# First phase: PSUM ring of the input transposes and the source of the attention-norm multiply on the vector engine

A Trainium2 kernel in raw Bass, reviewed for correctness before it was run.

## The reference

~~~python
import math, functools
import jax, jax.numpy as jnp
from jax import lax
import numpy as np
D_MODEL = 2048
BATCH = 1
SEQ = 256
DEPTH = 1
DEC_BATCH = 8
DEC_SEQ = 4
PAST_LEN = 1024
PAGE_SIZE = 128
A_HEADS = 8
A_DQK = 128
A_DV = 256
A_QK_W = A_HEADS * A_DQK
A_V_W = A_HEADS * A_DV
A_CHUNK = 64
GATE_CAP = 15.0
B_HEADS = 16
B_Q_LORA = 512
B_KV_LORA = 512
B_NOPE = 128
B_ROPE = 64
B_QK = B_NOPE + B_ROPE
B_V = 128
ROPE_THETA = 10000.0
Q_BLOCK = 128
ATTN_SCALE = B_QK ** -0.5
D_FF = 5632
CONV_W = 3
EPS = 1e-6
IN_SPLITS = (A_QK_W, A_QK_W, A_V_W, A_V_W, A_HEADS, A_HEADS, B_Q_LORA, B_KV_LORA, B_ROPE, D_MODEL, D_MODEL)
D_IN = sum(IN_SPLITS)
kernel_name = 'hybrid_mlstm_mla_convffn_step'
def rmsnorm(x, g):
    x32 = x.astype(jnp.float32)
    r = lax.rsqrt(jnp.mean(x32 * x32, axis=-1, keepdims=True) + EPS)
    return (x32 * r * g.astype(jnp.float32)).astype(x.dtype)
def soft_cap(x):
    return GATE_CAP * jnp.tanh(x / GATE_CAP)
def rope(x, pos):
    half = x.shape[-1] // 2
    freqs = ROPE_THETA ** (-jnp.arange(half, dtype=jnp.float32) / half)
    ang = pos.astype(jnp.float32)[..., None] * freqs
    cos = jnp.cos(ang).astype(x.dtype)
    sin = jnp.sin(ang).astype(x.dtype)
    x1, x2 = x[..., :half], x[..., half:]
    return jnp.concatenate([x1 * cos - x2 * sin, x2 * cos + x1 * sin], axis=-1)
def qk_norm(x_nope, x_rope, g_nope, g_rope):
    x = jnp.concatenate([x_nope, x_rope], axis=-1)
    return rmsnorm(x, jnp.concatenate([g_nope, g_rope, g_rope]))
def split_cols(z):
    parts = []
    off = 0
    for w in IN_SPLITS:
        parts.append(z[..., off:off + w])
        off += w
    return parts
def project_in(x, pos, g_attn_norm, w_in, b_gates, g_q_a, w_uq, g_qk_nope_q, g_qk_rope_q, g_kv_a):
    b, s, _ = x.shape
    xn = rmsnorm(x, g_attn_norm)
    z = jnp.einsum('bsd,de->bse', xn, w_in)
    qa, ka, va, oa, ia, fa, cq, ckv, kr, gate_a, gate_b = split_cols(z)
    q_a = qa.reshape(b, s, A_HEADS, A_DQK)
    k_a = ka.reshape(b, s, A_HEADS, A_DQK) * (A_DQK ** -0.5)
    v_a = va.reshape(b, s, A_HEADS, A_DV)
    i_pre = ia + b_gates[:A_HEADS]
    f_pre = fa + b_gates[A_HEADS:]
    q_b = jnp.einsum('bsc,che->bshe', rmsnorm(cq, g_q_a), w_uq)
    q_b = qk_norm(q_b[..., :B_NOPE], rope(q_b[..., B_NOPE:], pos[:, None]), g_qk_nope_q, g_qk_rope_q)
    c_kv = rmsnorm(ckv, g_kv_a)
    k_rope = rope(kr, pos)
    return q_a, k_a, v_a, i_pre, f_pre, oa, q_b, c_kv, k_rope, gate_a, gate_b
def mlstm_chunkwise(q, k, v, log_i, log_f, C0, n0, m0, chunk):
    bsz, nh, s, _ = q.shape
    nc = s // chunk
    def chunks(t):
        return jnp.moveaxis(t.reshape(t.shape[:2] + (nc, chunk) + t.shape[3:]), 2, 0)
    causal = jnp.tril(jnp.ones((chunk, chunk), dtype=bool))
    def step(carry, xc):
        C, n, m = carry
        qc, kc, vc, li, lf = xc
        bcum = jnp.cumsum(lf, axis=-1)
        log_w = bcum[..., :, None] - bcum[..., None, :] + li[..., None, :]
        log_w = jnp.where(causal, log_w, -jnp.inf)
        log_state = bcum + m[..., None]
        m_row = jnp.maximum(log_state, jnp.max(log_w, axis=-1))
        w = jnp.exp(log_w - m_row[..., None])
        w_state = jnp.exp(log_state - m_row)
        sc = jnp.einsum('bhld,bhsd->bhls', qc, kc) * w
        num = jnp.einsum('bhls,bhsv->bhlv', sc, vc) + w_state[..., None] * jnp.einsum('bhld,bhdv->bhlv', qc, C)
        den = jnp.sum(sc, axis=-1) + w_state * jnp.einsum('bhld,bhd->bhl', qc, n)
        h = num / jnp.maximum(jnp.abs(den), jnp.exp(-m_row))[..., None]
        b_last = bcum[..., -1]
        log_k = b_last[..., None] - bcum + li
        m_new = jnp.maximum(b_last + m, jnp.max(log_k, axis=-1))
        wk = jnp.exp(log_k - m_new[..., None])
        decay = jnp.exp(b_last + m - m_new)
        kw = kc * wk[..., None]
        C_new = decay[..., None, None] * C + jnp.einsum('bhsd,bhsv->bhdv', kw, vc)
        n_new = decay[..., None] * n + jnp.sum(kw, axis=2)
        return (C_new, n_new, m_new), h
    (C, n, m), h = lax.scan(step, (C0, n0, m0), tuple(chunks(t) for t in (q, k, v, log_i, log_f)))
    h = jnp.moveaxis(h, 0, 2).reshape(bsz, nh, s, v.shape[-1])
    return h, C, n, m
def mlstm_branch(q, k, v, i_pre, f_pre, o_pre, C0, n0, m0, g_out):
    b, s, nh, _ = q.shape
    f32 = jnp.float32
    tr = lambda t: jnp.swapaxes(t, 1, 2).astype(f32)
    log_i = soft_cap(i_pre.astype(f32))
    log_f = jax.nn.log_sigmoid(soft_cap(f_pre.astype(f32)))
    hid, C, n, m = mlstm_chunkwise(tr(q), tr(k), tr(v), tr(log_i), tr(log_f),
                                   C0.astype(f32), n0.astype(f32), m0.astype(f32), math.gcd(s, A_CHUNK))
    hid = jnp.swapaxes(hid, 1, 2)
    hid = rmsnorm(hid, g_out.reshape(nh, A_DV)).reshape(b, s, nh * A_DV).astype(o_pre.dtype)
    return hid * jax.nn.sigmoid(o_pre), C, n, m
def mla_keys(c_kv, k_rope, w_uk, g_kn, g_kr):
    k_nope = jnp.einsum('...sc,chd->...shd', c_kv, w_uk)
    k_r = jnp.broadcast_to(k_rope[..., None, :], k_nope.shape[:-1] + (B_ROPE,))
    return qk_norm(k_nope, k_r, g_kn, g_kr)
def mla_attend(q, k, c_kv, mask, w_uv):
    s = jnp.einsum('bqhe,bkhe->bhqk', q, k).astype(jnp.float32) * ATTN_SCALE
    s = jnp.where(mask, s, -jnp.inf)
    p = jax.nn.softmax(s, axis=-1).astype(c_kv.dtype)
    o_lat = jnp.einsum('bhqk,bkc->bqhc', p, c_kv)
    return jnp.einsum('bqhc,chv->bqhv', o_lat, w_uv)
def mla_prompt(q, c_kv, k_rope, w_uk, w_uv, g_kn, g_kr):
    b, s = q.shape[:2]
    k = mla_keys(c_kv, k_rope, w_uk, g_kn, g_kr)
    qb = math.gcd(s, Q_BLOCK)
    k_pos = jnp.arange(s)
    def block(i):
        start = i * qb
        q_blk = lax.dynamic_slice_in_dim(q, start, qb, axis=1)
        mask = k_pos[None, :] <= (start + jnp.arange(qb))[:, None]
        return mla_attend(q_blk, k, c_kv, mask, w_uv)
    o = lax.map(block, jnp.arange(s // qb))
    return jnp.moveaxis(o, 0, 1).reshape(b, s, B_HEADS * B_V)
def mla_sample(q, c_kv_new, k_rope_new, cache_kv_latent, cache_k_rope, page_table, layer, w_uk, w_uv, g_kn, g_kr):
    bd, s = q.shape[:2]
    past = page_table.shape[1] * cache_kv_latent.shape[2]
    k_pos = jnp.arange(past + s)
    q_pos = past + jnp.arange(s)
    mask = k_pos[None, :] <= q_pos[:, None]
    def one(args):
        pt, q_seq, c_new, r_new = args
        lat = jnp.concatenate([cache_kv_latent[layer, pt].reshape(past, B_KV_LORA).astype(c_new.dtype), c_new], axis=0)
        kr = jnp.concatenate([cache_k_rope[layer, pt].reshape(past, B_ROPE).astype(r_new.dtype), r_new], axis=0)
        k = mla_keys(lat, kr, w_uk, g_kn, g_kr)
        return mla_attend(q_seq[None], k[None], lat[None], mask, w_uv)[0]
    o = lax.map(one, (page_table, q, c_kv_new, k_rope_new))
    return o.reshape(bd, s, B_HEADS * B_V)
def conv_ffn(x, prev, w_up, w_conv, b_conv, w_down):
    s = x.shape[1]
    u = jnp.einsum('bsd,df->bsf', x, w_up)
    ext = jnp.concatenate([prev.astype(u.dtype), u], axis=1)
    c = b_conv + sum(ext[:, j:j + s] * w_conv[j] for j in range(CONV_W))
    gate, val = c[..., :D_FF], c[..., D_FF:]
    out = jnp.einsum('bsf,fd->bsd', jax.nn.silu(gate) * val, w_down)
    return out, ext[:, ext.shape[1] - (CONV_W - 1):]
def layer(x, pos, C0, n0, m0, conv0, attend, g_attn_norm, w_in, b_gates, g_q_a, w_uq, g_qk_nope_q, g_qk_rope_q,
          g_kv_a, g_mlstm_out, w_branch_a, w_branch_b, w_out, g_ffn_norm, w_up, w_conv, b_conv, w_down):
    q_a, k_a, v_a, i_pre, f_pre, o_pre, q_b, c_kv, k_rope, gate_a, gate_b = project_in(
        x, pos, g_attn_norm, w_in, b_gates, g_q_a, w_uq, g_qk_nope_q, g_qk_rope_q, g_kv_a)
    h_a, C, n, m = mlstm_branch(q_a, k_a, v_a, i_pre, f_pre, o_pre, C0, n0, m0, g_mlstm_out)
    h_b = attend(q_b, c_kv, k_rope)
    merged = jax.nn.sigmoid(gate_a) * (h_a @ w_branch_a) + jax.nn.sigmoid(gate_b) * (h_b @ w_branch_b)
    x = x + merged @ w_out
    f, conv_new = conv_ffn(rmsnorm(x, g_ffn_norm), conv0, w_up, w_conv, b_conv, w_down)
    return x + f, (c_kv, k_rope, C, n, m, conv_new)
def setup_inputs(seed: int = 0) -> dict:
    key = jax.random.key(seed)
    ks = jax.random.split(key, 40)
    f32 = jnp.float32
    n_pages = PAST_LEN // PAGE_SIZE
    n_used = DEC_BATCH * n_pages
    n_pool = n_used + (n_used + 3) // 4
    nrm = lambda k, shape, s=1.0: s * jax.random.normal(k, shape, f32)
    gain = lambda k, shape: 1.0 + 0.05 * jax.random.normal(k, shape, f32)
    b_gates = jnp.concatenate([nrm(ks[10], (DEPTH, A_HEADS), 0.01), 3.0 + nrm(ks[11], (DEPTH, A_HEADS), 0.5)], axis=-1)
    page_table = jax.random.permutation(ks[9], n_pool)[:n_used].reshape(DEC_BATCH, n_pages).astype(jnp.int32)
    return {
        'x_prompt': nrm(ks[0], (BATCH, SEQ, D_MODEL)),
        'x_sample': nrm(ks[1], (DEC_BATCH, DEC_SEQ, D_MODEL)),
        'cache_kv_latent': nrm(ks[2], (DEPTH, n_pool, PAGE_SIZE, B_KV_LORA)),
        'cache_k_rope': nrm(ks[3], (DEPTH, n_pool, PAGE_SIZE, B_ROPE)),
        'state_mlstm_C': nrm(ks[4], (DEPTH, DEC_BATCH, A_HEADS, A_DQK, A_DV), 0.2),
        'state_mlstm_n': nrm(ks[5], (DEPTH, DEC_BATCH, A_HEADS, A_DQK), 0.2),
        'state_mlstm_m': jax.random.uniform(ks[6], (DEPTH, DEC_BATCH, A_HEADS), f32, 0.0, 3.0),
        'state_conv': nrm(ks[7], (DEPTH, DEC_BATCH, CONV_W - 1, 2 * D_FF)),
        'page_table': page_table,
        'g_attn_norm': gain(ks[12], (DEPTH, D_MODEL)),
        'w_in': nrm(ks[13], (DEPTH, D_MODEL, D_IN), D_MODEL ** -0.5),
        'b_gates': b_gates,
        'g_q_a': gain(ks[14], (DEPTH, B_Q_LORA)),
        'w_uq': nrm(ks[15], (DEPTH, B_Q_LORA, B_HEADS, B_QK), B_Q_LORA ** -0.5),
        'g_qk_nope_q': gain(ks[16], (DEPTH, B_NOPE)),
        'g_qk_rope_q': gain(ks[17], (DEPTH, B_ROPE // 2)),
        'g_kv_a': gain(ks[18], (DEPTH, B_KV_LORA)),
        'w_uk': nrm(ks[19], (DEPTH, B_KV_LORA, B_HEADS, B_NOPE), B_KV_LORA ** -0.5),
        'w_uv': nrm(ks[20], (DEPTH, B_KV_LORA, B_HEADS, B_V), B_KV_LORA ** -0.5),
        'g_qk_nope_k': gain(ks[21], (DEPTH, B_NOPE)),
        'g_qk_rope_k': gain(ks[22], (DEPTH, B_ROPE // 2)),
        'g_mlstm_out': gain(ks[23], (DEPTH, A_V_W)),
        'w_branch_a': nrm(ks[24], (DEPTH, A_V_W, D_MODEL), A_V_W ** -0.5),
        'w_branch_b': nrm(ks[25], (DEPTH, B_HEADS * B_V, D_MODEL), (B_HEADS * B_V) ** -0.5),
        'w_out': nrm(ks[26], (DEPTH, D_MODEL, D_MODEL), D_MODEL ** -0.5),
        'g_ffn_norm': gain(ks[27], (DEPTH, D_MODEL)),
        'w_up': nrm(ks[28], (DEPTH, D_MODEL, 2 * D_FF), D_MODEL ** -0.5),
        'w_conv': nrm(ks[29], (DEPTH, CONV_W, 2 * D_FF), CONV_W ** -0.5),
        'b_conv': nrm(ks[30], (DEPTH, 2 * D_FF), 0.01),
        'w_down': nrm(ks[31], (DEPTH, D_FF, D_MODEL), D_FF ** -0.5),
    }
def reference(x_prompt, x_sample, cache_kv_latent, cache_k_rope, state_mlstm_C, state_mlstm_n, state_mlstm_m,
              state_conv, page_table, g_attn_norm, w_in, b_gates, g_q_a, w_uq, g_qk_nope_q, g_qk_rope_q, g_kv_a,
              w_uk, w_uv, g_qk_nope_k, g_qk_rope_k, g_mlstm_out, w_branch_a, w_branch_b, w_out, g_ffn_norm,
              w_up, w_conv, b_conv, w_down):
    f32 = jnp.float32
    bp, s_p, _ = x_prompt.shape
    s_s = x_sample.shape[1]
    past = page_table.shape[1] * cache_kv_latent.shape[2]
    pos_p = jnp.arange(s_p, dtype=jnp.int32)
    pos_s = past + jnp.arange(s_s, dtype=jnp.int32)
    hp, hs = x_prompt, x_sample
    new_p, new_s = [], []
    for l in range(DEPTH):
        wl = (g_attn_norm[l], w_in[l], b_gates[l], g_q_a[l], w_uq[l], g_qk_nope_q[l], g_qk_rope_q[l], g_kv_a[l],
              g_mlstm_out[l], w_branch_a[l], w_branch_b[l], w_out[l], g_ffn_norm[l], w_up[l], w_conv[l], b_conv[l],
              w_down[l])
        attend_p = functools.partial(mla_prompt, w_uk=w_uk[l], w_uv=w_uv[l], g_kn=g_qk_nope_k[l], g_kr=g_qk_rope_k[l])
        attend_s = functools.partial(mla_sample, cache_kv_latent=cache_kv_latent, cache_k_rope=cache_k_rope,
                                     page_table=page_table, layer=l, w_uk=w_uk[l], w_uv=w_uv[l],
                                     g_kn=g_qk_nope_k[l], g_kr=g_qk_rope_k[l])
        C0 = jnp.zeros((bp, A_HEADS, A_DQK, A_DV), f32)
        n0 = jnp.zeros((bp, A_HEADS, A_DQK), f32)
        m0 = jnp.zeros((bp, A_HEADS), f32)
        conv0 = jnp.zeros((bp, CONV_W - 1, 2 * D_FF), x_prompt.dtype)
        hp, st_p = layer(hp, pos_p, C0, n0, m0, conv0, attend_p, *wl)
        hs, st_s = layer(hs, pos_s, state_mlstm_C[l], state_mlstm_n[l], state_mlstm_m[l], state_conv[l], attend_s, *wl)
        new_p.append(st_p)
        new_s.append(st_s)
    dts = (cache_kv_latent.dtype, cache_k_rope.dtype, state_mlstm_C.dtype, state_mlstm_n.dtype,
           state_mlstm_m.dtype, state_conv.dtype)
    stk = lambda lst, i: jnp.stack([st[i] for st in lst], axis=0).astype(dts[i])
    kv_latent_p, k_rope_p, mlstm_C_p, mlstm_n_p, mlstm_m_p, conv_p = [stk(new_p, i) for i in range(6)]
    kv_latent_s, k_rope_s, mlstm_C_s, mlstm_n_s, mlstm_m_s, conv_s = [stk(new_s, i) for i in range(6)]
    return (hp, hs, kv_latent_p, k_rope_p, mlstm_C_p, mlstm_n_p, mlstm_m_p, conv_p,
            kv_latent_s, k_rope_s, mlstm_C_s, mlstm_n_s, mlstm_m_s, conv_s)
_drawn_inputs = setup_inputs
def setup_inputs(seed=0):
    import zlib
    import numpy as np
    out = dict(_drawn_inputs(seed))
    spreads = {}
    factors = {'cache_k_rope': 3.895,
     'g_q_a': 8.0,
     'g_qk_nope_q': 8.0,
     'g_qk_rope_q': 8.0,
     'g_qk_nope_k': 8.0,
     'g_qk_rope_k': 8.0,
     'g_mlstm_out': 3.666,
     'b_conv': 7.969}
    for name, (base, spread) in spreads.items():
        noise = np.random.default_rng([zlib.crc32(name.encode()), seed]).standard_normal(out[name].shape)
        drawn = base * np.exp(spread * noise) if base else spread * noise
        out[name] = __import__('jax').numpy.asarray(drawn.astype(out[name].dtype))
    for name, factor in factors.items():
        out[name] = (out[name] * factor).astype(out[name].dtype)
    return out
~~~

## The kernel before

This version passed the check below.

Parts that the change does not touch are left out, as marked.

~~~python
from contextlib import ExitStack
import math
import numpy as np
import concourse.bass as bass
from concourse import mybir
F32 = mybir.dt.float32
F32R = mybir.dt.float32r
I32 = mybir.dt.int32
ALU = mybir.AluOpType
ACT = mybir.ActivationFunctionType
AX = mybir.AxisListType
P = 128
D = 2048
KC = D // P
S_P, NB, S_S = 256, 8, 4
N_S = NB * S_S
T = S_P + N_S
TILES = [(0, 128), (128, 128), (256, 32)]
PAST, PAGE = 1024, 128
NPG = PAST // PAGE
NPOOL = 80
AH, DQK, DV = 8, 128, 256
BH, QL, KVL, NOPE, ROPE, BV = 16, 512, 512, 128, 64, 128
LC = KVL // P
BQK = NOPE + ROPE
SCALE = BQK ** -0.5
CAP = 15.0
FF = 5632
FC = FF // P
CW = 3
EPS = 1e-6
NEG = -1e30
O_Q, O_K, O_V, O_O = 0, 1024, 2048, 4096
O_I, O_CQ, O_CKV, O_KR, O_GA, O_GB = 6144, 6160, 6672, 7184, 7248, 9296
GRP = FC // 2
KD = GRP // 2
# ... lines 37 to 124 left out
def build(nc, A, O):
    ctx = ExitStack()
    def sb(stack, name, shape, dt=F32):
        return stack.enter_context(nc.sbuf_tensor(name, shape, dt))
    def lasting(name):
        return ctx.enter_context(nc.semaphore(name))
    phase_sems = []
    def sem(name):
        phase_sems.append(nc.alloc_semaphore(name=name))
# ... lines 134 to 139 left out
    NID = 2 * P + 1
    table_dram = nc.inline_tensor(table, "shape_tables").ap()
    table2_dram = nc.inline_tensor(table2, "turn_tables").ap()
    xT_dram = nc.dram_tensor("xT_scratch", (P, KC, T), F32, kind="Internal").ap()
    hb_dram = nc.dram_tensor("hb_scratch", (P, BH, T), F32, kind="Internal").ap()
    xnH_dram = nc.dram_tensor("xnH_scratch", (P, KC, T), F32, kind="Internal").ap()
    nm_dram = nc.dram_tensor("nm_scratch", (AH, T), F32, kind="Internal").ap()
    xnL_dram = nc.dram_tensor("xnL_scratch", (P, KC, T), F32, kind="Internal").ap()
    with ctx:
        bank = [ctx.enter_context(nc.psum_tensor(f"bank{i}", [P, 512], F32)) for i in range(8)]
        cst = sb(ctx, "cst", [P, table.shape[1]])
        vec = sb(ctx, "vec", [P, 60])
        gate_tok = sb(ctx, "gate_tok", [P, 3, 2 * AH])
        stage = sb(ctx, "stage", [P, 4, KC * P])
        XB, WB = 4 * KC * T, 8 * KC * P
# ... lines 155 to 158 left out
        ARENA = nc.sbuf_base - 2 * XB - 2 * WB
# ... lines 160 to 177 left out
        G_ATTN, G_FFN, G_ML, G_QA, G_KVA, G_NQ, G_NK, G_RQ, G_RK = 0, 16, 32, 48, 52, 56, 57, 58, 59
# ... lines 179 to 203 left out
        def split_hi(act, n, width=P, kc=KC):
# ... lines 205 to 208 left out
            act.activation(h, a, ACT.Copy).then_inc(w_hi, 1)
        def split_lo(dve, n, width=P, kc=KC):
            need(dve, w_hi, n.of(1, 1))
            a = stage[:, n.mod(4), :].rearrange("p (k m) -> p k m", m=P)[:, 0:kc, 0:width]
# ... lines 213 to 256 left out
        class Norm:
# ... lines 258 to 283 left out
            def vector(self, dve):
# ... lines 285 to 287 left out
                for c in range(self.n):
# ... lines 289 to 292 left out
                    else:
                        dst = self.src[:, c, :]
                    dve.scalar_tensor_tensor(dst, self.src[:, c, :], vec[:, self.gain + c:self.gain + c + 1], self.buf["r"][:],
                                             ALU.mult, ALU.mult).then_inc(nm["y"], 1)
                    if self.H is not None and c >= 1:
# ... lines 298 to 313 left out
        GW = 2 * BQK
        QCH, KCH, VCH = 0, BH // 2, BH // 2 + 4
        HB = BH // 2
        W0 = ROPE + 2 * AH
        h2 = ROPE // 2
        with ExitStack() as heads:
# ... lines 320 to 328 left out
            KT = arena("KT", [P, BH, S_P], XB)
# ... lines 330 to 336 left out
            rw = sb(heads, "rw", [P, 3 * P])
            rb = sb(heads, "rb", [P, T])
            ssx = sb(heads, "ssx", [P, 3])
            rc = sb(heads, "rc", [P, T])
# ... lines 341 to 345 left out
            sums = sb(heads, "sums_p", [P, 4, 2])
            t2_, s_sb = rb, rc[:, 0:S_P]
            x_tok = x_reg[:].rearrange("p (t d) -> p t d", t=3)
            qT = x_reg[:, 0:BH * T].rearrange("p (h t) -> p h t", h=BH)
            sqq = x_reg[:, BH * T:BH * T + 4 * T].rearrange("p (s t) -> p s t", s=4)
            xT = xT_reg[:].rearrange("p (k t) -> p k t", k=KC)
            qr = xT_reg[:, 0:HB * T].rearrange("p (h t) -> p h t", h=HB)
            sqk = xT_reg[:, HB * T:HB * T + 4 * T].rearrange("p (s t) -> p s t", s=4)
            sqr = xT_reg[:, (HB + 4) * T:(HB + 6) * T].rearrange("p (s t) -> p s t", s=2)
            smp = xT_reg[:, (HB + 6) * T:(HB + 6) * T + BH * N_S].rearrange("p (h s) -> p h s", h=BH)
            cqH, cqL = (qlat[:].rearrange("p k b o h s -> p (k b o h s)")[:, i * LC * T:(i + 1) * LC * T].rearrange("p (k t) -> p k t", k=LC) for i in range(2))
            yx = c_tok[:].rearrange("p t c -> p (t c)")[:, 0:4 * T].rearrange("p (k t) -> p k t", k=4)
            sqc = c_tok[:].rearrange("p t c -> p (t c)")[:, 0:LC * T].rearrange("p (k t) -> p k t", k=LC)
            uk2 = arena("uk2", [P, KVL], XB + BH * S_P * 4)
# ... lines 360 to 376 left out
            x_in = [sem(f"x_in{t}") for t in range(3)]
            x_t, x_cp, x_one, x_ss, x_rt, x_rc, x_rw, x_rb, x_re, x_y, x_H, x_L = (
                sem("x_" + x) for x in ("t", "cp", "one", "ss", "rt", "rc", "rw", "rb", "re", "y", "H", "L"))
            xT_out, xH_out, xL_out = sem("xT_out"), sem("xH_out"), sem("xL_out")
            c_land = [sem(f"c_land{s}") for s in range(4)]
# ... lines 382 to 403 left out
            PAIRS = BH // 2
            def uq_part(which, p):
                return ws[which][:, (p + 1) % 2, 0:LC * GW].rearrange("p (k m) -> p k m", k=LC)
            with nc.Block() as blk:
                @blk.sync
                def _(sp):
                    sp.dma_start(cst[:, 0:NID], table_dram[:, 0:NID]).then_inc(id_in, 16)
                    sp.dma_start(x_tok[0:N_S, 2, :], A["x_sample"].rearrange("b s d -> (b s) d")).then_inc(x_in[2], 16)
                    for t in range(2):
                        sp.dma_start(x_tok[:, t, :], A["x_prompt"][0, t * P:(t + 1) * P]).then_inc(x_in[t], 16)
                    sp.wait_ge(rows_zero, 1)
                    for name, r0, nr in (("g_attn_norm", G_ATTN, 16), ("g_ffn_norm", G_FFN, 16), ("g_mlstm_out", G_ML, 16),
                                         ("g_q_a", G_QA, 4), ("g_kv_a", G_KVA, 4), ("g_qk_nope_q", G_NQ, 1), ("g_qk_nope_k", G_NK, 1)):
                        sp.dma_start(rows[r0:r0 + nr, :], A[name][0].rearrange("(c p) -> c p", p=P)).then_inc(rows_in, 16)
# ... lines 418 to 442 left out
                        else:
                            sp.wait_ge(v_mm, 2 * (i - VCH) + 2)
                    def chunk(i):
                        if i < 4:
                            sp.wait_ge(w_lo, N0 + i - 3)
                        else:
                            read(i - 4)
                        view, c0, width = ((uq_v, i * GW, GW) if i < KCH else (uk_v, (i - KCH) * 512, 512) if i < VCH else
                                           (uv_v, (i - VCH) * 512, 512))
                        sp.dma_start(chunk_of(i, width), view[:, :, c0:c0 + width]).then_inc(c_land[slot_of(i)], 16)
                    chunk(0)
                    chunk(1)
                    sp.wait_ge(x_cp, KC)
                    sp.dma_start(xT_dram, xT).then_inc(xT_out, 16)
                    for i in range(2, 6):
                        chunk(i)
                    sp.wait_ge(x_L, KC)
                    sp.dma_start(xnL_dram, xnL[:].bitcast(F32)).then_inc(xL_out, 16)
                    chunk(6)
                    sp.wait_ge(x_H, KC)
                    sp.dma_start(xnH_dram, xnH[:].bitcast(F32)).then_inc(xH_out, 16)
                    for i in range(7, VCH):
                        chunk(i)
                    sp.wait_ge(kg_r, 2)
                    store(sp, kr_p, krr[:, 0:2, :])
                    store(sp, kr_s, krr[0:N_S, 2, :])
                    sp.wait_ge(ct_ev, 3)
                    store(sp, kv_p, c_tok[:, 0:2, :])
                    store(sp, kv_s, c_tok[0:N_S, 2, :])
                    for i in range(VCH, VCH + 4):
                        chunk(i)
                    def uk_again(g):
                        read(VCH + g)
                        sp.dma_start(chunk_of(VCH + g, 512), uk_v[:, :, g * 512:(g + 1) * 512]).then_inc(uk_land[g], 16)
                    def out(p):
                        sp.wait_ge(e_oev, 2 * p + 2)
                        sp.dma_start(hb_dram[:, 2 * p:2 * p + 2, 0:S_P], ho[:, p % 2]).then_inc(e_st[p % 2], 16)
                    uk_again(0)
                    uk_again(1)
                    for p in range(PAIRS):
                        out(p)
                        if p == 2:
                            uk_again(2)
                        if p == 4:
                            uk_again(3)
                @blk.tensor
                def _(pe):
                    pe.wait_ge(id_in, 16)
                    for t in (2, 0, 1):
                        pe.wait_ge(x_in[t], 16)
                    def turn_x(c):
                        need(pe, x_cp, c - 2)
                        for t, (t0, n) in enumerate(TILES):
                            tr = pe.transpose(bank[4 + c % 3][:, t0:t0 + n], x_tok[0:n, t, c * P:(c + 1) * P], ident[0:n, 0:n])
                        tr.then_inc(x_t, 1)
                    for c in range(3):
                        turn_x(c)
                    pe.wait_ge(rows_in, 16 * 15)
                    pe.transpose(bank[3][:, 0:60], rows[:], ident[0:60, 0:60]).then_inc(vec_t, 1)
                    pe.wait_ge(x_rw, 1)
                    for t, (t0, n) in enumerate(TILES):
                        mm = pe.matmul(bank[7][:, t0:t0 + n], rw[0:n, t * P:(t + 1) * P], ident[0:n, 0:n], start=True, stop=True)
                    mm.then_inc(x_rb, 1)
                    def half(n, k):
                        out_ = bank[n][:, 0:T]
                        w_ = ws["hi"][:, n, k * P:(k + 1) * P]
                        pe.matmul(out_, w_, xnH[:, k, :], start=k == 0, stop=False)
                        pe.matmul(out_, w_, xnL[:, k, :], start=False, stop=False)
                    for c in range(3, 7):
                        turn_x(c)
                    for k in range(0, KC, 2):
                        for c in range(k, k + 2):
                            pe.wait_ge(x_L, c + 1)
                            for n in range(2):
                                if c == 0:
                                    pe.wait_ge(w_hi, n + 1)
                                half(n, c)
                        for c in range(k + 7, min(k + 9, KC)):
                            turn_x(c)
                    for n in range(2):
                        pe.wait_ge(w_lo, n + 1)
                        for k in range(KC):
                            mm = pe.matmul(bank[n][:, 0:T], ws["lo"][:, n, k * P:(k + 1) * P], xnH[:, k, :], start=False, stop=k == KC - 1)
                        mm.then_inc(w_done, 1)
                    def latent_sums(i, b):
                        for c in range(LC):
                            pe.wait_ge(z_free[c], i + 1)
                            mm = pe.matmul(b[:, 0:T], ones, sqc[:, c, :], start=c == 0, stop=c == LC - 1)
                        mm.then_inc(a_sum, 1)
                    pe.wait_ge(vec_in, 1)
                    for n in range(2, 9):
                        block(pe, At(n), At(n), lambda k: xnH[:, k, :], lambda k: xnL[:, k, :], width=W0 if n == 8 else P)
                        if n == 4:
                            pe.wait_ge(x_re, 1)
                            latent_sums(0, bank[7])
                    def queries(p):
                        w_, wl = uq_part("hi", p), uq_part("lo", p)
                        pe.wait_ge(uq_hi, p + 1)
                        pe.wait_ge(uq_lo, p + 1)
                        def product(out, w, wl):
                            for k in range(LC):
                                pe.matmul(out, w(k), cqH[:, k, :], start=k == 0, stop=False)
                                pe.matmul(out, w(k), cqL[:, k, :], start=False, stop=False)
                                mm = pe.matmul(out, wl(k), cqH[:, k, :], start=False, stop=k == LC - 1)
                            return mm
# ... lines 548 to 578 left out
                    def ra(p):
                        return y[:, p % 2, :]
                    pe.wait_ge(x_cp, KC)
                    pe.wait_ge(cst_in, 16)
                    pe.wait_ge(cp_in, 16)
                    pe.wait_ge(cq_lo, 1)
                    for p in range(PAIRS):
                        queries(p)
                        if p == 0:
                            latent_sums(1, bank[5])
                            pe.wait_ge(z_free[0], 3)
                            for t, (t0, n) in enumerate(TILES):
                                tr = pe.transpose(bank[6][0:n, t * W0:(t + 1) * W0], zkr[:, t0:t0 + n], ident[0:W0, 0:W0])
                            tr.then_inc(kg_t, 1)
                        else:
# ... lines 594 to 635 left out
                    def latent_rows(t):
                        need(pe, ct_ev, t)
                        t0, n = TILES[t]
                        for k in range(LC):
                            tr = pe.transpose(bank[7][0:n, k * P:(k + 1) * P], ckvT[:, k, t0:t0 + n], ident)
                        tr.then_inc(ct_t, 1)
                    pe.wait_ge(a_n, 2 * LC)
                    for h in range(BH + 3):
# ... lines 644 to 648 left out
                        if h == 1:
                            pe.wait_ge(kg_d, 1)
                            for t, (t0, n) in enumerate(TILES):
                                tr = pe.transpose(bank[4][:, t0:t0 + n], krr2[0:n, t].rearrange("p a e -> p (a e)"), ident[0:n, 0:n])
                            tr.then_inc(r_t, 1)
                            pe.wait_ge(q_smp, 3 * PAIRS)
# ... lines 655 to 728 left out
                        pe.wait_ge(e_nm, 2 * h + 2)
                        if h == 0:
                            pe.wait_ge(u_ab, 4)
                        need(pe, e_tev, h)
                        for d in range(3):
                            tr = pe.transpose(bank[6][:, d * P:(d + 1) * P], sm[:, h % 4, d * P:(d + 1) * P], ident)
                        tr.then_inc(e_t, 1)
                    def values(h):
                        pe.wait_ge(e_tev, h + 1)
                        pe.wait_ge(v_ev, 2 * (h // 4) + 2)
                        if h == 0:
                            pe.wait_ge(u_l, 4 * LC)
                        need(pe, e_oev, h)
                        cols = slice(h * BV, (h + 1) * BV)
                        pe.matmul(bank[7][:, 0:S_P], vv[:, 0, cols], pT[:, h % 2, 0:S_P], start=True, stop=False)
                        pe.matmul(bank[7][:, P:S_P], vv[:, 1, cols], pT[:, h % 2, S_P:], start=False, stop=True).then_inc(e_o, 1)
                    def step(p):
                        turn_p(2 * p)
                        if p:
                            values(2 * p - 1)
                        turn_p(2 * p + 1)
                        if p < 4:
                            values_of(2 + p // 2, p % 2)
                        if p + 2 < PAIRS:
                            scores(p + 2)
                        values(2 * p)
                    values_of(0, 0)
                    values_of(0, 1)
                    absorbed(3)
                    new_keys()
                    scores(0)
                    values_of(1, 0)
                    values_of(1, 1)
                    scores(1)
                    for p in range(PAIRS):
                        step(p)
                    values(BH - 1)
                @blk.scalar
                def _(act):
                    act.wait_ge(id_in, 16)
                    act.wait_ge(x_one, 1)
                    junk = KT[:].rearrange("p (t h) s -> p t (h s)", t=2)
                    for i, t in enumerate((2, 0, 1)):
                        n = TILES[t][1]
                        act.wait_ge(x_in[t], 16)
                        need(act, x_ss, i - 1)
                        act.activation(junk[0:n, i % 2], x_tok[0:n, t, :], ACT.Square, accum_out=ssx[0:n, t:t + 1]).then_inc(x_ss, 1)
                    act.wait_ge(x_ss, 3)
                    act.activation(ssx[:], ssx[:], ACT.Sqrt, scale=1.0 / D, bias=eps).then_inc(x_rt, 1)
                    def copied(c):
                        act.wait_ge(x_t, c + 1)
                        act.activation(xT[:, c, :], bank[4 + c % 3][:, 0:T], ACT.Copy).then_inc(x_cp, 1)
                    def high(c):
                        act.wait_ge(x_y, c + 1)
                        act.activation(xnH[:, c, :], yx[:, c % 4, :], ACT.Copy).then_inc(x_H, 1)
                    for c in range(3):
                        copied(c)
                    act.wait_ge(x_rb, 1)
                    act.activation(rb[:], bank[7][:, 0:T], ACT.Copy).then_inc(x_re, 1)
                    split_hi(act, At(0))
                    for c in range(KC):
                        if c + 3 < KC:
                            copied(c + 3)
                        high(c)
                        if c == 1:
                            split_hi(act, At(1))
                    def uq_high(p):
                        landed(act, p)
                        act.wait_ge(w_done, 8 + min(p, 1))
                        need(act, c_done, p - 1)
                        w_ = chunk_of(p, GW).rearrange("p k (a e) -> p k a e", a=2)
                        h_ = uq_part("hi", p)
                        for k in range(LC):
                            act.activation(h_[:, k, 0:2 * NOPE].rearrange("p (a e) -> p a e", a=2), w_[:, k, :, 0:NOPE], ACT.Copy)
                        ins = act.activation(h_[:, :, 2 * NOPE:].rearrange("p k (a e) -> p k a e", a=2), w_[:, :, :, NOPE:], ACT.Copy)
                        ins.then_inc(uq_hi, 1)
                    def root(i, b):
                        act.wait_ge(a_sum, i + 1)
                        need(act, a_n, LC * i)
                        act.activation(rc[:], b[:, 0:T], ACT.Sqrt, scale=1.0 / QL, bias=eps).then_inc(a_rt, 1)
                    def small(m):
                        act.wait_ge(w_done, m + 1)
                        z = bank[m % 4]
                        if m == 8:
                            act.activation(zkr[:], z[0:W0, 0:T], ACT.Copy).then_inc(z_free[0], 1)
                            return
                        dst = cqT if m < 4 else ckvT
                        act.activation(dst[:, m % 4, :], z[:, 0:T], ACT.Copy)
                        if m >= 4:
                            act.wait_ge(a_sum, 1)
                        act.activation(sqc[:, m % 4, :], z[:, 0:T], ACT.Square).then_inc(z_free[m % 4], 1)
                    for n in range(2, 9):
                        if n == 8:
                            act.wait_ge(gates_in, 16)
                        split_hi(act, At(n), width=W0 if n == 8 else P)
                        small(n - 2)
                        if n == 6:
                            root(0, bank[7])
                        if n == 7:
                            act.wait_ge(a_n, LC)
                            act.activation(cqH, cqT[:], ACT.Copy).then_inc(cq_hi, 1)
                    small(7)
                    uq_high(0)
# ... lines 832 to 947 left out
                    values_of(1, 1)
                    for p in range(PAIRS):
                        turned_p(2 * p)
                        if p:
                            out(2 * p - 1)
                        turned_p(2 * p + 1)
                        if p + 1 < PAIRS:
                            exps(2 * p + 2)
                            exps(2 * p + 3)
                            scaled(2 * p + 2)
                            scaled(2 * p + 3)
                        if p < 4:
                            values_of(2 + p // 2, p % 2)
                        out(2 * p)
                    out(BH - 1)
                @blk.gpsimd
                def _(pool):
                    for c in range(KC):
                        pool.wait_ge(x_H, c + 1)
                        pool.tensor_tensor(xnL[:, c, :], yx[:, c % 4, :], xnH[:, c, :].bitcast(F32), ALU.subtract).then_inc(x_L, 1)
                    for p in range(PAIRS):
                        for a in range(2):
                            h = 2 * p + a
                            pool.wait_ge(q_sq, h + 1)
                            pool.tensor_copy(smp[:, h, :], sqq[:, h % 4, S_P:]).then_inc(q_smp, 1)
                        pool.wait_ge(q_rsq, p + 1)
                        pool.tensor_copy(sqrS[:, p, :], sqr[:, p % 2, S_P:]).then_inc(q_smp, 1)
                    pool.wait_ge(c_done, PAIRS)
                    for h in range(BH):
                        pool.wait_ge(k_sq, h + 1)
                        pool.tensor_copy(sqkS[:, h, :], sqk[:, h % 4, S_P:]).then_inc(k_smp, 1)
                @blk.vector
                def _(dve):
                    dve.memset(rows[:], 0.0).then_inc(rows_zero, 1)
                    dve.memset(ssx[:], 1.0).then_inc(x_one, 1)
                    dve.memset(krg[:], 0.0).then_inc(kg_z, 1)
                    dve.memset(cnH[:].bitcast(F32), 0.0).then_inc(cn_z, 1)
                    dve.memset(cnL[:].bitcast(F32), 0.0).then_inc(cn_z, 1)
                    dve.wait_ge(x_rt, 1)
                    dve.reciprocal(ssx[:], ssx[:]).then_inc(x_rc, 1)
                    dve.wait_ge(x_rc, 1)
                    dve.tensor_copy(rw[:].rearrange("p (t m) -> p t m", t=3), ssx[:].unsqueeze(2).broadcast_to([P, 3, P])).then_inc(x_rw, 1)
                    dve.wait_ge(vec_t, 1)
                    dve.tensor_copy(vec[:], bank[3][:, 0:60]).then_inc(vec_in, 1)
                    dve.wait_ge(vec_in, 1)
                    dve.scalar_tensor_tensor(gq[:, 0:1], vec[:, G_NQ:G_NQ + 1], SCALE, vec[:, G_NK:G_NK + 1], ALU.mult, ALU.mult).then_inc(q_g, 1)
                    dve.scalar_tensor_tensor(gq[:, 1:2], vec[:, G_RQ:G_RQ + 1], SCALE, vec[:, G_RK:G_RK + 1], ALU.mult, ALU.mult).then_inc(q_g, 1)
                    dve.wait_ge(x_re, 1)
                    for c in range(KC):
                        dve.wait_ge(x_cp, c + 1)
                        need(dve, x_L, c - 3)
                        dve.scalar_tensor_tensor(yx[:, c % 4, :], xT[:, c, :], vec[:, G_ATTN + c:G_ATTN + c + 1], rb[:], ALU.mult, ALU.mult).then_inc(x_y, 1)
                        if c == 12:
                            split_lo(dve, At(0))
                    split_lo(dve, At(1))
                    def latent(i, dst, gain):
                        dve.wait_ge(a_rt, i + 1)
                        dve.reciprocal(rc[:], rc[:]).then_inc(a_rc, 1)
                        dve.wait_ge(a_rc, i + 1)
                        for c in range(LC):
                            dve.scalar_tensor_tensor(dst[:, c, :], dst[:, c, :], vec[:, gain + c:gain + c + 1], rc[:], ALU.mult, ALU.mult).then_inc(a_n, 1)
                    def uq_low(p):
                        dve.wait_ge(uq_hi, p + 1)
                        w_ = chunk_of(p, GW).rearrange("p k (a e) -> p k a e", a=2)
                        h_, l_ = uq_part("hi", p), uq_part("lo", p)
                        for k in range(LC):
                            dve.tensor_tensor(l_[:, k, 0:2 * NOPE].rearrange("p (a e) -> p a e", a=2), w_[:, k, :, 0:NOPE],
                                              h_[:, k, 0:2 * NOPE].rearrange("p (a e) -> p a e", a=2).bitcast(F32), ALU.subtract)
                        dve.tensor_tensor(l_[:, :, 2 * NOPE:].rearrange("p k (a e) -> p k a e", a=2), w_[:, :, :, NOPE:],
                                          h_[:, :, 2 * NOPE:].rearrange("p k (a e) -> p k a e", a=2).bitcast(F32), ALU.subtract).then_inc(uq_lo, 1)
                    for n in range(2, 9):
                        split_lo(dve, At(n), width=W0 if n == 8 else P)
                        if n == 6:
                            latent(0, cqT, G_QA)
                        if n == 7:
                            dve.wait_ge(cq_hi, 1)
                            dve.tensor_tensor(cqL, cqT[:], cqH.bitcast(F32), ALU.subtract).then_inc(cq_lo, 1)
                    dve.wait_ge(cst_in, 16)
                    dve.wait_ge(cp_in, 16)
                    uq_low(0)
                    uq_low(1)
                    def rotated(p):
                        dve.wait_ge(q_ra, p + 1)
                        dve.tensor_tensor(qr[:, p, :], y[:, p % 2, :], cosT, ALU.mult).then_inc(q_c, 1)
                        dve.wait_ge(q_pm, p + 1)
                        need(dve, q_rot, p)
                        dve.tensor_tensor(t2_[:], bank[6][:, 0:T], sinT, ALU.mult).then_inc(q_t2, 1)
                        dve.wait_ge(q_t2, p + 1)
                        dve.wait_ge(q_c, p + 1)
                        dve.tensor_tensor(qr[:, p, :], qr[:, p, :], t2_[:], ALU.add).then_inc(q_rot, 1)
                    def key_rope():
                        dve.wait_ge(kg_ev, 2)
                        k1, k2 = krg[:, :, 0:h2], krg[:, :, h2:ROPE]
                        for j, (x, w) in enumerate(((k1, cos), (k2, sin), (k2, cos), (k1, sin))):
                            dve.tensor_tensor(rot[:, j], x, w, ALU.mult).then_inc(kg_m, 1)
                        dve.wait_ge(kg_m, 4)
                        dve.tensor_tensor(krr[:, :, 0:h2], rot[:, 0], rot[:, 1], ALU.subtract).then_inc(kg_r, 1)
                        dve.tensor_tensor(krr[:, :, h2:], rot[:, 2], rot[:, 3], ALU.add).then_inc(kg_r, 1)
                        dve.wait_ge(kg_r, 2)
                        dve.tensor_copy(krr2[:, :, 1, :], krr).then_inc(kg_d, 1)
                    def new_latents():
                        dve.wait_ge(cn_z, 2)
                        dve.tensor_copy(cnH[:, :, 0:N_S], ckvT[:, :, S_P:]).then_inc(cn_h, 1)
                        dve.wait_ge(cn_h, 1)
                        dve.tensor_tensor(cnL[:, :, 0:N_S], ckvT[:, :, S_P:], cnH[:, :, 0:N_S].bitcast(F32), ALU.subtract).then_inc(cn_l, 1)
# ... lines 1053 to 1154 left out
        with ExitStack() as ph:
            NJ = NPG + 1
            HQ = BH * S_S
            HALF = NPG // 2
            GC = 512
            UC = BH * NOPE + 2 * HQ
            GROUPS = [(0, 3), (3, 6), (6, 9), (9, 12), (12, 16)]
            KG = len(GROUPS)
# ... lines 1163 to 1204 left out
            M = sb(ph, "M", [P, 2, 3, AH])
# ... lines 1206 to 1213 left out
            MT = spare[0:AH, 992:992 + 2 * T].rearrange("p (x t) -> p x t", x=2)
# ... lines 1215 to 1246 left out
            with nc.Block() as blk:
# ... lines 1248 to 1523 left out
                def _(dve):
# ... lines 1525 to 1702 left out
                    dve.tensor_copy(ol[:, 0:2 * P], bank[0][:, 0:2 * P]).then_inc(f_hq, 1)
                    split_lo(dve, At(N0))
        kept.close()
        recycle()
        N_A = N0 + 6 * AH
        GATES = 8
# ... lines 1709 to 1716 left out
        DVE_ = DV + 1
        with ExitStack() as ph:
# ... lines 1719 to 1724 left out
            W = sb(ph, "W", [P, 416])
# ... lines 1726 to 1740 left out
            H = {x: sem("h_" + x) for x in names}
# ... lines 1742 to 1746 left out
            LAST = AH - 1
# ... lines 1748 to 1761 left out
            with nc.Block() as blk:
# ... lines 1763 to 1952 left out
                def _(dve):
                    def step(h, j):
# ... lines 1955 to 1997 left out
                        if j == 3:
                            for c in range(2):
                                dve.wait_ge(H["ht"], h.of(2, c + 1))
                                read_out(dve, h, 5)
                                need(dve, H["L"], h.of(2))
                                dve.scalar_tensor_tensor(yh[:, c, :], bank[4 + c][:, 0:T], vec[:, bass.ds(h.of(2, G_ML + c), 1)], so[:, c, :],
                                                         ALU.mult, ALU.mult).then_inc(H["y"], 1)
                            for c in range(2):
# ... lines 2006 to 2019 left out
                    def heads_(h, n, blocks, chain):
                        for j in range(steps(h)):
                            if blocks:
                                split_lo(dve, n + (j + 1))
                            if chain and j < 6:
                                step(h - 1, j)
# ... lines 2026 to 2035 left out
        N_B = N_A + 2 * KC
        N_O = N_B + 2 * KC
        N_U = N_O + KC
# ... lines 2039 to 2053 left out
        HB_PIECES = [(2, 0, 3), (3, 3, 6), (4, 6, 9), (5, 9, 12), (6, 12, 14), (7, 14, 16)]
# ... lines 2055 to 2065 left out
        with nc.Block() as blk:
# ... lines 2067 to 2079 left out
            def _(pe):
# ... lines 2081 to 2083 left out
                def pair_a(c):
                    for m in range(4):
                        H_, L_ = (xnH, xnL) if m % 2 else (haH, haL)
# ... lines 2087 to 2089 left out
                def pair_b(c):
                    for m in range(4):
                        H_, L_ = (xnH, xnL) if m % 2 else (hbH, hbL)
# ... lines 2093 to 2128 left out
            def _(dve):
                for i in range(GATES):
                    n = At(N_A + GATES + i)
                    split_lo(dve, n + 1)
                    for j, (p, q0, q1) in enumerate(HB_PIECES):
                        if p == i:
# ... lines 2135 to 2138 left out
                def pair_a(c):
                    for m in range(4):
                        split_lo(dve, at_a(c, m + 1))
                        if m % 2:
                            z, g = at_a(c, m - 1), at_a(c, m)
# ... lines 2144 to 2149 left out
                def pair_b(c):
                    for m in range(4):
                        split_lo(dve, at_b(c, m + 1))
                        if m % 2:
                            z, g = at_b(c, m - 1), at_b(c, m)
# ... lines 2155 to 2166 left out
        CR = 2 * NB + CW + 1
        QF = 2 * FC // 8
        EXT = 2 + S_P + NB * (2 + S_S)
        CE = EXT - 2
        NX = GRP - KC
        PER_G = 2 * GRP + 2 * KC
# ... lines 2173 to 2182 left out
        a32 = sb(ctx, "a32", [P, 2, T])
        rb = sb(ctx, "rb_f", [P, T])
        cvo, yb, yl = out_rows[:, 0:18 * P].rearrange("p (r m) -> p r m", m=P), out_rows[:, 18 * P:24 * P], out_rows[:, 24 * P:30 * P]
        yb, yl = (b.rearrange("p (t m) -> p t m", t=3) for b in (yb, yl))
# ... lines 2187 to 2227 left out
        with nc.Block() as blk:
# ... lines 2229 to 2361 left out
            def _(act):
# ... lines 2363 to 2366 left out
                def high(c):
                    n = At(N_O + c)
                    act.wait_ge(z_free[n.mod(4)], n.div(4, 1))
                    act.activation(xnH[:, c, :], hT[:, c, :], ACT.Copy, scale=vec[:, G_FFN + c:G_FFN + c + 1]).then_inc(n_H, 1)
                    need(act, n_acc, c - 1)
                    act.activation(sqs[:, c % 2, :], hT[:, c, :], ACT.Square).then_inc(n_sq, 1)
# ... lines 2373 to 2382 left out
                act.wait_ge(n_sum, 1)
                act.activation(rb[:], bank[7][:, 0:T], ACT.Sqrt, scale=1.0 / D, bias=eps).then_inc(n_rt, 1)
                for g in range(2):
                    def up(j, beyond=False):
# ... lines 2387 to 2477 left out
            def _(dve):
# ... lines 2479 to 2483 left out
                def low(c):
                    dve.wait_ge(n_H, c + 1)
                    dve.scalar_tensor_tensor(xnL[:, c, :], hT[:, c, :], vec[:, G_FFN + c:G_FFN + c + 1], xnH[:, c, :].bitcast(F32),
                                             ALU.mult, ALU.subtract).then_inc(n_L, 1)
                for c in range(KC):
                    if c:
                        added(c - 1)
                    split_lo(dve, At(N_O + c + 1))
                    if c:
                        low(c - 1)
                added(KC - 1)
                low(KC - 1)
                split_lo(dve, At(N_U + 1))
                dve.wait_ge(n_rt, 1)
                dve.reciprocal(rb[:], rb[:]).then_inc(n_r, 1)
                dve.wait_ge(u_zero, 1)
                dve.wait_ge(n_r, 1)
                for g in range(2):
                    def up(j, beyond=False):
                        for m in range(4):
# ... lines 2504 to 2507 left out
                            z = bank[n.mod(4)]
                            dve.tensor_tensor(e[:, kind, a, 2:2 + S_P], z[:, 0:S_P], rb[:, 0:S_P], ALU.mult)
                            dve.tensor_tensor(samples(e[:, kind, a])[:, :, 2:], z[:, S_P:T].rearrange("p (b s) -> p b s", b=NB),
                                              rb[:, S_P:].rearrange("p (b s) -> p b s", b=NB), ALU.mult).then_inc(z_free[n.mod(4)], 1)
                            split_lo(dve, n + 2, kc=KD if last_up(j, m) else KC)
                            row = bass.ds(conv_row(g, j, m), 1)
                            c_ = cc[:, kind, a, 0:CE]
# ... lines 2515 to 2533 left out
                    def down(c):
                        for m in range(4):
# ... lines 2536 to 2541 left out
                            if not (last and g == 1):
                                split_lo(dve, n + 2, kc=KC if last else KD)
                    down_bodies(dve, down)
                k = 3 * (KC // 2 - 1)
                dve.wait_ge(y_t, k + 2)
                dve.tensor_copy(yl[:, 1, :], bank[5][:, 0:2 * P]).then_inc(y_mid, 1)
OUTPUTS = {
# ... lines 2549 to 2556 left out
def kernel(**inputs):
# ... lines 2558 to 2561 left out
    for name, value in inputs.items():
        a = np.ascontiguousarray(value)
        arrays[f"in_{name}_dram"] = a
        ins[name] = nc.dram_tensor(f"in_{name}_dram", a.shape, mybir.dt.from_np(a.dtype), kind="ExternalInput").ap()
    for i, (name, shape) in enumerate(OUTPUTS.items()):
        outs[name] = nc.dram_tensor(f"out_{i}_dram", shape, F32, kind="ExternalOutput").ap()
# ... lines 2568 to 2571 left out
~~~

## The change

The input transposes now rotate over four PSUM banks (4, 5, 6, 2) instead of three, so the tensor engine can run further ahead. The vector engine forms the normalised columns straight from the PSUM bank instead of re-reading the SBUF copy `xT`, which the scalar engine still makes for the DRAM scratch. The tensor engine waits for both readers before it writes a bank again. The low split of weight block 0 moves behind the sixteen-column loop so that the loop runs without interruption.

~~~diff
--- before.py
+++ after.py
@@ -490,11 +490,12 @@
                     pe.wait_ge(id_in, 16)
                     for t in (2, 0, 1):
                         pe.wait_ge(x_in[t], 16)
                     def turn_x(c):
-                        need(pe, x_cp, c - 2)
+                        need(pe, x_cp, c - 3)
+                        need(pe, x_y, c - 3)
                         for t, (t0, n) in enumerate(TILES):
-                            tr = pe.transpose(bank[4 + c % 3][:, t0:t0 + n], x_tok[0:n, t, c * P:(c + 1) * P], ident[0:n, 0:n])
+                            tr = pe.transpose(bank[(4, 5, 6, 2)[c % 4]][:, t0:t0 + n], x_tok[0:n, t, c * P:(c + 1) * P], ident[0:n, 0:n])
                         tr.then_inc(x_t, 1)
                     for c in range(3):
                         turn_x(c)
                     pe.wait_ge(rows_in, 16 * 15)
@@ -776,9 +777,9 @@
                     act.wait_ge(x_ss, 3)
                     act.activation(ssx[:], ssx[:], ACT.Sqrt, scale=1.0 / D, bias=eps).then_inc(x_rt, 1)
                     def copied(c):
                         act.wait_ge(x_t, c + 1)
-                        act.activation(xT[:, c, :], bank[4 + c % 3][:, 0:T], ACT.Copy).then_inc(x_cp, 1)
+                        act.activation(xT[:, c, :], bank[(4, 5, 6, 2)[c % 4]][:, 0:T], ACT.Copy).then_inc(x_cp, 1)
                     def high(c):
                         act.wait_ge(x_y, c + 1)
                         act.activation(xnH[:, c, :], yx[:, c % 4, :], ACT.Copy).then_inc(x_H, 1)
                     for c in range(3):
@@ -995,11 +996,10 @@
                     dve.wait_ge(x_re, 1)
                     for c in range(KC):
                         dve.wait_ge(x_cp, c + 1)
                         need(dve, x_L, c - 3)
-                        dve.scalar_tensor_tensor(yx[:, c % 4, :], xT[:, c, :], vec[:, G_ATTN + c:G_ATTN + c + 1], rb[:], ALU.mult, ALU.mult).then_inc(x_y, 1)
-                        if c == 12:
-                            split_lo(dve, At(0))
+                        dve.scalar_tensor_tensor(yx[:, c % 4, :], bank[(4, 5, 6, 2)[c % 4]][:, 0:T], vec[:, G_ATTN + c:G_ATTN + c + 1], rb[:], ALU.mult, ALU.mult).then_inc(x_y, 1)
+                    split_lo(dve, At(0))
                     split_lo(dve, At(1))
                     def latent(i, dst, gain):
                         dve.wait_ge(a_rt, i + 1)
                         dve.reciprocal(rc[:], rc[:]).then_inc(a_rc, 1)
~~~

## The check

The check is the build for the chip, then a run in the instruction-level simulator with its race detector on. The run must end, and the outputs must be finite and agree with the reference within bounds. The ways it can end:

A. it passes
B. a data race: two accesses to the same memory (SBUF, PSUM or DRAM) that nothing orders, a PSUM bank conflict among them
C. a semaphore race: a wait that different increments can meet, or an increment or clear that is not ordered with a wait and can change what the wait sees
D. deadlock or hang: instructions wait on each other for ever, whether the build finds the cycle, the simulator stops, or the run times out
E. NaN or inf turns up in an output or on the way
F. wrong values: finite, but they differ from the reference by more than the check allows
G. a read of memory that was never written or still holds another tile's data, or an access out of bounds
H. the build refuses the kernel: no space, an operand or instruction that the hardware rules do not allow, or a check of the builder such as low-precision accumulation
I. the chip stops the program with an error

## The review, before the run

**Ring reuse.** `turn_x(c)` writes bank `(4, 5, 6, 2)[c % 4]`, last filled for column c-4.
- Scalar's read of c-4 is complete at `x_cp >= c-3`, and vector's at `x_y >= c-3`. Both are waited for: `need(pe, x_cp, c - 3)` and `need(pe, x_y, c - 3)`.
- For c = 0..3 the thresholds are at most 0. The old code already called `need` with such values.
- `x_cp` is incremented only by `copied`, and `x_y` only in this vector loop. Each reaches 16, in order.

**Two readers of one bank.** The PSUM page of the Trainium skill says that two engines touching one bank and quadrant collide, reads against reads included.
- Vector keeps `dve.wait_ge(x_cp, c + 1)`, so scalar's read of that bank has finished before vector's begins.
- Scalar's next read of the bank, `copied(c+4)`, waits for `x_t >= c+5`. That transpose was held by `x_y >= c+1`, so vector is done.
- Neighbouring columns lie in different banks.

**Bank 2 after the loop.** This place deserves the least trust, because bank 2 also serves weight block n=2, and the later `pe.wait_ge(x_cp, KC)` comes too late to protect it.
- Columns 3, 7, 11 and 15 use bank 2. The last PE pass at c=15 waits for `x_L >= 16`.
- Pool raises that after `x_H >= 16`. Scalar raises `x_H` after `x_y >= 16`, and vector's column 15 waited for `x_cp >= 16`.
- Both reads of bank 2 are therefore ordered before block n=2, with no reliance on in-order completion within scalar.
- The same chain covers the last vector reads of banks 4, 5 and 6 (columns 12, 13, 14) before `queries` and `latent_sums(1, bank[5])`.
- Blocks 0 and 1 accumulate in banks 0 and 1, the gain transpose uses 3 and the row scale uses 7, so no open accumulation shares bank 2.

**Deadlock.**
- PE issues `turn_x(3..6)` before its first half product. `turn_x(6)` needs `x_cp` 3 and `x_y` 3.
- `copied(0..2)` precede scalar's wait on `x_rb`. Vector's first three columns need only `x_re`, `x_cp` 3 and the gains, all of which come from earlier PE work.
- The k=0 pass needs `w_hi` 2, which scalar reaches after `copied(4)` and `high(1)`. `turn_x(4)` is already issued.
- After pass k, PE issues `turn_x(k+7)` and `turn_x(k+8)`. The latter needs vector column k+4, which needs `x_L >= k+1` and `x_cp >= k+5`.
- That pass has already waited for `x_L >= k+2`, and `turn_x(k+4)` was issued earlier. `high(k+1)` follows `copied(k+4)`, also already available. No cycle appears.

**Moved split.** `split_lo(dve, At(0))` still precedes `At(1)`, so `w_lo` counts the same. PE needs `w_lo` 1 only after all sixteen columns. The load that refills stage slot 0 starts later, but nothing in the column loop needs it: only weight blocks 0 and 1 are used there.

**yx, rb, xT.** `need(dve, x_L, c - 3)` still protects the four `yx` slots. `rb` is ordered by `x_re` as before. `xT` loses a reader, and its store still waits for `x_cp` 16, so its later reuse is no less safe.

**Operands and values.** `scalar_tensor_tensor` has one PSUM tensor, one SBUF tensor and a `[P, 1]` scalar. This respects the one-PSUM-input rule on that same skill page. The shape is [128, 288] fp32 within one bank. Vector now reads the fp32 numbers that scalar's plain Copy wrote to `xT`, so results should be unchanged. The three transposes fill columns 0..287, and `x_t` rises on the last, so no unwritten bytes are read.

The remaining doubt is hidden code that might touch bank 2 early. The visible uses give no sign of it.

A 93%, B 3%, C 0.5%, D 1.5%, E 0.3%, F 0.7%, G 0.5%, H 0.4%, I 0.1%.

Forecast: A

## The result

The version passed the check. It also gave the right result on a Trainium2 chip.

## An earlier try

An earlier version of this change failed with a data race:

~~~text
PsumBankConflict: PSUM bank conflict (core 0): Activation READ(bank2) and the earlier DVE READ(bank2) both use PSUM bank 2, partitions 0-31, and nothing orders them: the earlier instruction is DVE instruction #14 and engine Activation is only synchronized with DVE instructions through #7. Two engines may not access one 2048-byte PSUM bank within the same 32-partition quadrant at the same time, reads included and whether or not their bytes overlap (here partitions 0-127 on DVE and 0-127 on Activation): the bank is one single-ported RAM per partition and the hardware does not arbitrate. On trn2 the NEFF runs to completion and NRT reports TRAINIUM_NC_ERROR_TYPE_PSUM_COLLISION (NRT_EXEC_COMPLETED_WITH_ERR, code 1004), a colliding read can return corrupted data and a colliding Activation or DVE write is mostly dropped; measured for every pairing of a PE write, an Activation read or write and a DVE read or write in one block, clean across quadrants and across banks. Order the two with a semaphore wait, or put them on different banks. (neuron-cc's scheduler fences such pairs, in a pass concourse does not run; Tile serializes the accesses to each PSUM bank.)
[cut]
~~~

From that version to this one:

~~~diff
--- before.py
+++ after.py
@@ -989,19 +989,19 @@
                     dve.wait_ge(x_rc, 1)
                     dve.tensor_copy(rw[:].rearrange("p (t m) -> p t m", t=3), ssx[:].unsqueeze(2).broadcast_to([P, 3, P])).then_inc(x_rw, 1)
                     dve.wait_ge(vec_t, 1)
                     dve.tensor_copy(vec[:], bank[3][:, 0:60]).then_inc(vec_in, 1)
                     dve.wait_ge(vec_in, 1)
                     dve.scalar_tensor_tensor(gq[:, 0:1], vec[:, G_NQ:G_NQ + 1], SCALE, vec[:, G_NK:G_NK + 1], ALU.mult, ALU.mult).then_inc(q_g, 1)
                     dve.scalar_tensor_tensor(gq[:, 1:2], vec[:, G_RQ:G_RQ + 1], SCALE, vec[:, G_RK:G_RK + 1], ALU.mult, ALU.mult).then_inc(q_g, 1)
                     dve.wait_ge(x_re, 1)
                     for c in range(KC):
-                        dve.wait_ge(x_t, c + 1)
+                        dve.wait_ge(x_cp, c + 1)
                         need(dve, x_L, c - 3)
                         dve.scalar_tensor_tensor(yx[:, c % 4, :], bank[(4, 5, 6, 2)[c % 4]][:, 0:T], vec[:, G_ATTN + c:G_ATTN + c + 1], rb[:], ALU.mult, ALU.mult).then_inc(x_y, 1)
                     split_lo(dve, At(0))
                     split_lo(dve, At(1))
                     def latent(i, dst, gain):
                         dve.wait_ge(a_rt, i + 1)
                         dve.reciprocal(rc[:], rc[:]).then_inc(a_rc, 1)
                         dve.wait_ge(a_rc, i + 1)
                         for c in range(LC):
~~~

## Which parts matter

Each of these was run through the same check:

- the change without its part at lines 494 to 496 (from `need(pe, x_cp, c - 2)`) of the kernel before: failed with a data race ("PsumBankConflict: PSUM bank conflict (core 0): DVE READ(bank4) and the earlier PE WRITE(bank4) both use PSUM bank 4, partitions 0-31, and nothing orders them: the earlier instruction is PE instruction #15 and engine DVE is only synchronized with PE instructions through #13. Two engines may not access one 2048-byte PSUM bank within the same 32-partition quadrant at the same time, reads included and whether or not their bytes overlap (here partitions 0-127 on PE and 0-127 on DVE): the bank is one single-ported RAM per partition and the hardware does not ar")
- the change without its part at lines 780 to 780 (from `act.activation(xT[:, c, :], bank[4 + c % 3][:, 0:T], ACT.Copy).then_in`) of the kernel before: failed with a data race ("PsumBankConflict: PSUM bank conflict (core 0): Activation READ(bank4) and the earlier DVE READ(bank4) both use PSUM bank 4, partitions 0-31, and nothing orders them: the earlier instruction is DVE instruction #11 and engine Activation is only synchronized with DVE instructions through #7. Two engines may not access one 2048-byte PSUM bank within the same 32-partition quadrant at the same time, reads included and whether or not their bytes overlap (here partitions 0-127 on DVE and 0-127 on Activation): the bank is one single-ported RAM per partition and t")
- the change without its part at lines 999 to 1001 (from `dve.scalar_tensor_tensor(yx[:, c % 4, :], xT[:, c, :], vec[:, G_ATTN +`) of the kernel before: passed the check

## Why

**Two readers of one bank.** Scalar copies column c out of `bank[(4, 5, 6, 2)[c % 4]]`, and vector reads the same bank for the multiply. What orders the pair is `dve.wait_ge(x_cp, c + 1)`: vector starts only after scalar's copy of that column has completed.

The earlier try had `dve.wait_ge(x_t, c + 1)` there, so both engines waited only for the transpose. It failed with Activation and DVE both reading bank 2. The visible vector code issues five memsets, the reciprocal, the `rw` copy (seventh), the `vec` copy and two `gq` products. Column 0 is then the eleventh instruction and column 3 the fourteenth. That fits the tool's DVE #14 in bank 2, and its #7 as the `rw` copy, which scalar knows through `x_rb`.

Columns 0 to 2 escaped in that try because `copied(0)` to `copied(2)` come before the activation that raises `x_re`, and vector waits for `x_re` before its loop. Column 3 is the first pair that nothing in the printed code but a wait on `x_cp` orders.

**Writing a bank again.** `need(pe, x_y, c - 3)` holds `turn_x(c)` until vector has read column c-4. Vector's read of that column itself followed scalar's, so this wait also implies `x_cp >= c-3`. By that reading `need(pe, x_cp, c - 3)` is redundant here; dropping it alone is not run.

With the tensor-engine part left out, PE kept the ring of three and waited for scalar alone. The race was DVE READ(bank4) against PE instruction #15. Nine transposes, the gain transpose and three `rw` products make thirteen, so #15 is the second transpose of column 3, in bank 4 + 3 % 3 = 4. Vector's column 0 still reads bank 4. That run reverted the ring and the waits together, so the `x_y` wait alone is not isolated.

**One ring in three places.** PE, scalar and vector must compute the same bank. With scalar's line left out, `copied(3)` read bank 4 + 3 % 3 = 4 against DVE #11, which is column 0 in bank 4. Nothing orders those two, because `x_cp` and `x_y` were counted for another mapping. Scalar would also have copied the wrong column, but the run stopped at the race first.

**Leaving the ring.** Bank 2 later takes weight block 2. PE waits for `x_L` 16, which follows `x_H` 16, `x_y` 16 and, through vector's last column, `x_cp` 16. Both reads of column 15 are therefore over. The version passed; no run removed this chain.

**Progress and counts.** `turn_x(k+8)` needs vector's column k+4, which needs `x_L >= k+1`. PE's pass over k and k+1 has already waited for `x_L >= k+2`. The run ended, so no cycle exists. Both splits still follow in order, so `w_lo` keeps its meaning.

**What was not essential.** With vector's part left out, so that it reads `xT` and splits at `c == 12`, the check passed. The ring of four works with either source. Whether the change saves any time is not shown.

## On a chip

The version also gave the right result on a Trainium2 chip, so for that run the question is answered. The PSUM page of the Trainium skill says reads near the edge of a collision can be wrong even without an error, so the ordering argument in the code carries more than one clean run does. Nothing shown gives the speed.

## The review in hindsight

The forecast was right. The deciding step was "Vector keeps `dve.wait_ge(x_cp, c + 1)`, so scalar's read of that bank has finished before vector's begins", together with the rule that reads against reads count as a collision. The earlier try, which differs in exactly that wait, failed on exactly that pair.

The runs support a second step in part, the check of the reuse waits for column c-4. The run that reverted the tensor-engine part, ring and waits together, raced on a vector read that the old wait ignores.

One ranking is not borne out by the runs. The review gave least trust to bank 2 after the loop; no run failed there, though none removed that chain. All three failing runs broke inside the ring: the order of the two readers, the tensor engine's ring and reuse waits taken together, and scalar's bank index. The review did check the order of the readers and the reuse waits, but it did not state that the three engines compute the same bank, and it spent its strongest warning elsewhere. It also did not notice that the `x_y` wait already implies the `x_cp` wait.

## What to carry to other kernels

When a second engine starts to read a PSUM bank directly, check at least two new orders, besides its order after the write that fills the bank: one against the other reader, since reads also collide, and one from its last read back to the engine that refills the bank. A wait on the producer alone gives neither. When a ring changes its banks or length, check that every engine computes the same bank for the same trip, because the semaphore counts assume one shared mapping.
